# A change to a kernel

A Trainium2 kernel in raw Bass. Each change is traced through the code before it is run; then its result is given, and at the end why.

## The inputs

From the reference program:

~~~python
D_MODEL = 1024
BATCH = 1
SEQ = 1024
DEPTH = 1
CHUNK = 64
N_META = 16
D_MIX = D_MODEL
D_A = D_MIX // 2
HEAD_A = 64
H_A = D_A // HEAD_A
LORA_W = 64
LORA_A = 64
LORA_G = 128
DECAY_SCALE = math.exp(-0.5)
GN_EPS_A = 64e-5
D_B = D_MIX - D_A
H_B = 4
HEAD_B = D_B // H_B
ROPE_BASE = 10000.0
GN_EPS_B = 1e-5
P_A = 3 * D_A + LORA_W + LORA_A + LORA_G
P_B = 4 * D_B
P_IN = P_A + P_B
N_GROUPS = 4
EXPERTS_PER_GROUP = 8
N_EXPERTS = N_GROUPS * EXPERTS_PER_GROUP
TOP_K = 2
D_EXPERT = 512
MOE_BLOCK = 128
NORM_EPS = 1e-6
kernel_name = 'hybrid_rwkv7_retention_hmoe'
_drawn_inputs = setup_inputs
def setup_inputs(seed: int = 0) -> dict:
    key = jax.random.key(seed)
    ks = iter(jax.random.split(key, 32))
    f32 = jnp.float32
    nrm = lambda shape, scale: jax.random.normal(next(ks), shape, f32) * scale
    D = D_MODEL
    return {
        'x': nrm((BATCH, SEQ, D), 1.0),
        'meta_tokens': nrm((N_META, D), 1.0),
        'norm_mix': 1.0 + nrm((DEPTH, D), 0.02),
        'w_in': nrm((DEPTH, D, P_IN), D ** -0.5),
        'shift_mu': jax.random.uniform(next(ks), (DEPTH, P_A), f32, 0.1, 0.9),
        'decay_w0': jax.random.uniform(next(ks), (DEPTH, D_A), f32, -3.0, 3.0),
        'decay_up': nrm((DEPTH, LORA_W, D_A), 0.5 * LORA_W ** -0.5),
        'iclr_a0': nrm((DEPTH, D_A), 0.5),
        'iclr_up': nrm((DEPTH, LORA_A, D_A), 0.5 * LORA_A ** -0.5),
        'gate_up': nrm((DEPTH, LORA_G, D_A), LORA_G ** -0.5),
        'k_k': 0.85 + nrm((DEPTH, D_A), 0.05),
        'k_a': 1.0 + nrm((DEPTH, D_A), 0.05),
        'r_k': nrm((DEPTH, D_A), 0.1),
        'ln_w_a': 1.0 + nrm((DEPTH, D_A), 0.02),
        'ln_b_a': nrm((DEPTH, D_A), 0.02),
        'gn_w_b': 1.0 + nrm((DEPTH, D_B), 0.02),
        'w_out': nrm((DEPTH, D_MIX, D), D_MIX ** -0.5),
        'norm_ffn': 1.0 + nrm((DEPTH, D), 0.02),
        'router_group_w': nrm((DEPTH, D, N_GROUPS), D ** -0.5),
        'router_group_b': nrm((DEPTH, N_GROUPS), 0.01),
        'router_expert_w': nrm((DEPTH, D, N_EXPERTS), D ** -0.5),
        'router_expert_b': nrm((DEPTH, N_EXPERTS), 0.01),
        'moe_w_gate': nrm((DEPTH, N_EXPERTS, D, D_EXPERT), D ** -0.5),
        'moe_w_up': nrm((DEPTH, N_EXPERTS, D, D_EXPERT), D ** -0.5),
        'moe_w_down': nrm((DEPTH, N_EXPERTS, D_EXPERT, D), D_EXPERT ** -0.5),
        'norm_final': 1.0 + nrm((D,), 0.02),
    }
def setup_inputs(seed=0):
    import zlib
    import numpy as np
    out = dict(_drawn_inputs(seed))
    spreads = {}
    factors = {'k_k': 12.132,
     'ln_w_a': 11.381,
     'ln_b_a': 12.337,
     'gn_w_b': 9.553,
     'router_group_b': 19.445,
     'router_expert_b': 21.707,
     'norm_final': 7.85,
     'norm_ffn': 3.857}
    for name, (base, spread) in spreads.items():
        noise = np.random.default_rng([zlib.crc32(name.encode()), seed]).standard_normal(out[name].shape)
        drawn = base * np.exp(spread * noise) if base else spread * noise
        out[name] = __import__('jax').numpy.asarray(drawn.astype(out[name].dtype))
    for name, factor in factors.items():
        out[name] = (out[name] * factor).astype(out[name].dtype)
    return out
~~~

## The kernel

This version passes the check below. Parts that the changes do not touch are left out, as marked.

~~~python
from contextlib import ExitStack
import math
import numpy as np
import concourse.bass as bass
from concourse import mybir
F32, F32R, I32 = mybir.dt.float32, mybir.dt.float32r, mybir.dt.int32
ACT = mybir.ActivationFunctionType
ALU = mybir.AluOpType
X = mybir.AxisListType.X
P = 128
D = 1024
KD = D // P
SEQ = 1024
N_META = 16
NT = SEQ // P + 1
PAD = P - N_META
ROWS = NT * P
C = 64
DA, HA, HEAD_A = 512, 8, 64
DB, HB, HEAD_B = 512, 4, 128
PA, PB = 3 * DA + 256, 4 * DB
# ... lines 22 to 24 left out
N_GROUPS, PER_GROUP, NE = 4, 8, 32
NR = N_GROUPS + NE
DE = 512
KE = DE // P
# ... lines 29 to 31 left out
NBLK = NE + EXTRA
# ... lines 33 to 46 left out
def shape_constants():
# ... lines 48 to 68 left out
    scale = HEAD_B ** -0.5
    rel = t - s
    c["ret_mask"] = np.concatenate([np.where(rel >= 0, np.exp(g * np.maximum(rel, 0)), 0.0) * scale for g in lg], 1)
    c["q_decay"] = np.exp(lg[None, :] * (s + 1))
    c["k_decay"] = np.exp(lg[None, :] * (C - 1 - s)) * scale
# ... lines 74 to 91 left out
        self.i, self.after = i, after
# ... lines 93 to 96 left out
def layer(nc, d, out):
    with ExitStack() as top:
        sems = {}
        def sem(name):
            if name not in sems:
                sems[name] = nc.alloc_semaphore(name=name)
            return sems[name]
# ... lines 104 to 107 left out
        def tile(stack, name, shape, dt=F32):
            return stack.enter_context(nc.sbuf_tensor(name, shape, dt))
        scr = lambda name, shape, dt=F32: nc.dram_tensor(name, shape, dt, kind="Internal").ap()
        z_dram = scr("z_rows", (ROWS + 1, PIN))
        h2_dram = scr("h2_rows", (ROWS, D))
        u2_dram = scr("u2_rows", (ROWS, D))
        y_dram = scr("y_slots", (NBLK * P, D))
# ... lines 115 to 118 left out
        half = tile(top, "minus_half", [P, 8])
# ... lines 120 to 124 left out
        def two_names(stack, name, shape, dt, other, other_shape, other_dt=F32):
            at = -(-nc.sbuf_base // 32) * 32
            first = tile(stack, name, shape, dt)
            assert nc.sbuf_base == at + 4 * math.prod(shape[1:])
            return first, nc.alloc_sbuf_tensor_at(other, other_shape, other_dt, offset=at)
        with ExitStack() as mixing:
            row_params, norm_work = two_names(mixing, "row_params", [P, len(ROW_PARAMS), DA], F32,
                                              "norm_work", [P, 4, D])
            rows = {n: row_params[:, i, :] for i, n in enumerate(ROW_PARAMS)}
            gain_ffn = tile(mixing, "norm_ffn_rows", [P, D])
            router_b = tile(mixing, "router_b", [P, NR])
            w_out, router_w = tile(mixing, "w_out", [P, KD, D]), tile(mixing, "router_w", [P, KD, NR])
# ... lines 137 to 141 left out
def project(nc, d, env):
    sem, tile, ps, ident, z_dram, consts, half = (env[k] for k in ("sem", "tile", "ps", "ident", "z_dram", "consts", "half"))
    y_dram, two_names, norm_work, rows, gain_ffn, router_b, w_out, router_w = (env[k] for k in (
        "y_dram", "two_names", "norm_work", "rows", "gain_ffn", "router_b", "w_out", "router_w"))
    with ExitStack() as s:
        u_hi = tile(s, "u_hi", [P, KD, ROWS], F32R)
        u_lo = tile(s, "u_lo", [P, KD, ROWS], F32R)
        h_in = [norm_work[:, b, :] for b in range(2)]
        u = [norm_work[:, 2 + b, :] for b in range(2)]
        gain = tile(s, "norm_mix_rows", [P, D])
        stat = tile(s, "stat", [P, 3, 2])
        shape = [P, KD, GROUP_COLS]
        w_lo, w_raw = zip(*(two_names(s, f"w_lo{b}", shape, F32R, f"w_raw{b}", shape) for b in range(2)))
# ... lines 155 to 164 left out
        with nc.Block() as block:
            @block.sync
            def _(sp):
# ... lines 168 to 171 left out
                sp.dma_start(gain[:], d["norm_mix"].partition_broadcast(P)).then_inc(sem("gain_loaded"), 16)
                sp.wait_ge(sem("h0_zeroed"), 1)
                sp.dma_start(h_in[0][PAD:P, :], d["meta_tokens"]).then_inc(sem("h_loaded0"), 16)
                sp.dma_start(h_in[1], x[0:P, :]).then_inc(sem("h_loaded1"), 16)
                sp.dma_start(consts[:], d["consts"]).then_inc(sem("consts_loaded"), 16)
                sp.dma_start(w_raw[0][:], w_view[:, :, 0:GROUP_COLS]).then_inc(sem("w_loaded0"), 16)
                for t in range(2, NT):
                    sp.wait_ge(sem("u_ready"), t - 1)
                    sp.dma_start(h_in[t % 2], x[(t - 1) * P:t * P, :]).then_inc(sem(f"h_loaded{t % 2}"), 16)
# ... lines 181 to 189 left out
                params = [(w_out[:, k, :], d["w_out"][k * P:(k + 1) * P, :]) for k in range(KD)]
                params += [(rows[name], d[name].partition_broadcast(P)) for name in ROW_PARAMS]
                params += [
                    (gain_ffn[:], d["norm_ffn"].partition_broadcast(P)),
                    (router_b[:, 0:N_GROUPS], d["router_group_b"].partition_broadcast(P)),
                    (router_b[:, N_GROUPS:NR], d["router_expert_b"].partition_broadcast(P)),
                    (router_w[:, :, 0:N_GROUPS], d["router_group_w"].rearrange("(k p) n -> p k n", p=P)),
                    (router_w[:, :, N_GROUPS:NR], d["router_expert_w"].rearrange("(k p) n -> p k n", p=P))]
                assert EXTRA % (NGRP // 2 - 1) == 0
                zero_share = EXTRA // (NGRP // 2 - 1)
                def group(g, b, n, last):
# ... lines 201 to 206 left out
                    for t in range(NT):
                        store(g, t)
                        if last:
                            for dst, src in params[t::NT]:
                                sp.dma_start(dst, src).then_inc(sem("mix_params"), 16)
                        elif b == 1 and t < zero_share:
                            sp.dma_start(y_dram[bass.ds((n * zero_share + NE + t) * P, P), :], zero_row
# ... lines 214 to 219 left out
            def _(act):
                def square(t):
# ... lines 222 to 226 left out
                    act.activation(u[b], h_in[b], ACT.Square, scale=D ** -0.5,
                                   accum_out=stat[:, 0, b:b + 1]).then_inc(sem("mean_square"), 1)
# ... lines 229 to 266 left out
            def _(pool):
                pool.memset(half[:], -0.5).then_inc(sem("half_ready"), 1)
                pool.wait_ge(sem("half_ready"), 1)
                for t in range(NT):
                    b = t % 2
                    pool.wait_ge(sem("mean_eps"), t + 1)
                    pool.tensor_tensor(stat[:, 2, b:b + 1], stat[:, 1, b:b + 1], half[:, 0:1], ALU.pow
                                       ).then_inc(sem("rstd_ready"), 1)
            @block.vector
            def _(dve):
                dve.memset(h_in[0], 0.0).then_inc(sem("h0_zeroed"), 1)
                dve.wait_ge(sem("gain_loaded"), 16)
                def norm(t):
# ... lines 280 to 284 left out
                    dve.scalar_tensor_tensor(u[b], h_in[b], stat[:, 2, b:b + 1], gain[:], ALU.mult, ALU.mult
# ... lines 286 to 313 left out
            def _(pe):
                pe.wait_ge(sem("consts_loaded"), 16)
                def turn(t):
# ... lines 317 to 320 left out
                    for k in range(KD):
# ... lines 322 to 324 left out
                def products(g, b, t):
# ... lines 326 to 328 left out
                    for k in range(KD):
                        for a, w, n3 in ((u_hi, w_hi, 0), (u_hi, w_lo, 1), (u_lo, w_hi, 2)):
                            mm = pe.matmul(acc, a[:, k, t * P:(t + 1) * P], w[b][:, k, :],
                                           start=(k == 0 and n3 == 0), stop=(k == KD - 1 and n3 == 2))
# ... lines 333 to 349 left out
def mix(nc, d, env):
    sem, tile, ps, ident, cst = (env[k] for k in ("sem", "tile", "ps", "ident", "cst"))
    rows, gain, router_b, w_out, router_w = (env[k] for k in ("rows", "gain_ffn", "router_b", "w_out", "router_w"))
    z_dram, h2_dram, u2_dram, consts, half, logits = (
        env[k] for k in ("z_dram", "h2_dram", "u2_dram", "consts", "half", "logits"))
    with ExitStack() as s:
        def sb(name, *shape):
            return tile(s, name, [P, *shape])
        mu = sb("mu", PA)
        lora_up, gate_up = sb("lora_up", DA), sb("gate_up", DA)
        z_cur, z_prev, z_ret = sb("z_cur", PA), sb("z_prev", PA), sb("z_ret", PB)
        rot, h_in = sb("rot", 2 * C), sb("h_res", D)
# ... lines 362 to 367 left out
        after_pair, turned_pair = sb("after_pair", D), sb("turned_pair", D)
        k_h, b_h = after_pair[:, 0:DA], after_pair[:, DA:D]
        k_t, b_t = turned_pair[:, 0:DA], turned_pair[:, DA:D]
# ... lines 371 to 384 left out
        z_cos, z_sin, qk = sb("z_cos", D), sb("z_sin", D), sb("qk", D)
# ... lines 386 to 392 left out
        u2_t = h_in[:].rearrange("p (k t) -> p k t", t=P)
# ... lines 394 to 397 left out
        def parity(ap):
            return ap.rearrange("p (q a c) -> p a q c", a=2, c=C)
        def bank_pair(b, at=0):
            return ps[:, b:b + 2, at:at + 256].rearrange("p a (q c) -> p a q c", c=C)
        def all_heads(mask):
            return mask.unsqueeze(1).to_broadcast([P, HA, C])
        def all_pairs(mask):
            return mask.unsqueeze(1).unsqueeze(1).to_broadcast([P, 2, 4, C])
        def run(eng, body):
            body(Turn(0, 1))
            with eng.Fori(2, NT) as v_:
                body(Turn(v_ - 1, v_))
            body(Turn(NT - 1, NT))
        def at(t, n=P):
            return slice(t.i * n, (t.i + 1) * n) if isinstance(t.i, int) else bass.ds(t.i * n, n)
# ... lines 413 to 423 stand in the diff
                    sp.dma_start(h2_dram[bass.ds((n - 1) * P, P), :], h2[:]).then_inc(sem("h2_stored"), 16)
                    sp.wait_ge(sem("u2_ready"), n)
                    sp.dma_start(u2_dram[bass.ds((n - 1) * P, P), :], u2[:]).then_inc(sem("u2_stored"), 16)
                def body(t):
                    if t.has_before:
                        sp.wait_ge(sem("zs_ready"), t.i)
                        sp.wait_ge(sem("zs_k_ready"), t.i)
                    sp.dma_start(z_cur[:], z_dram[bass.ds(t.i * P + 1, P), 0:PA]).then_inc(sem("z_cur_loaded"), 16)
                    sp.dma_start(z_prev[:], z_dram[bass.ds(t.i * P, P), 0:PA]).then_inc(sem("z_prev_loaded"), 16)
                    if t.has_before:
                        sp.wait_ge(sem("mixed_b_ready"), t.i)
                    sp.dma_start(z_ret[:], z_dram[bass.ds(t.i * P + 1, P), PA:PIN]).then_inc(sem("z_ret_loaded"), 16)
                    sp.dma_start(rot[:], d["rotation"][bass.ds(t.i * P, P), :]).then_inc(sem("rot_loaded"), 16)
                    if isinstance(t.i, int) and t.i == 0:
                        sp.dma_start(h_in[PAD:P, :], d["meta_tokens"]).then_inc(sem("h_res_loaded"), 16)
                    else:
                        store(t.i)
                        sp.wait_ge(sem("router_done"), t.i)
                        sp.dma_start(h_in[:], d["x"][bass.ds((t.i - 1) * P, P), :]).then_inc(sem("h_res_loaded"), 16)
# ... lines 443 to 447 left out
            def _(pool):
                for ap in (state[0], memory[0]):
                    pool.memset(ap[:], 0.0).then_inc(sem("states_zeroed"), 1)
                pool.wait_ge(sem("mu_loaded"), 16)
                def head_a_rstd(n):
                    pool.wait_ge(sem("head_a_rstd_in"), n)
                    pool.tensor_tensor(stat[:, 4, :], stat[:, 3, :], half[:, 0:HA], ALU.pow).then_inc(sem("head_a_rstd"), 1)
                def h2_rstd(n):
                    pool.wait_ge(sem("h2_rstd_in"), n)
                    pool.tensor_tensor(stat[:, 7, 1:2], stat[:, 7, 0:1], half[:, 0:1], ALU.pow).then_inc(sem("h2_rstd"), 1)
                def r_and_v(ap):
                    return ap[:, 0:4 * DA].rearrange("p (a c) -> p a c", c=2 * DA)[:, :, 0:DA]
                def body(t):
# ... lines 461 to 464 left out
                    pool.tensor_tensor(z_prev[:], z_prev[:], mu[:], ALU.mult).then_inc(sem("shift_scaled"), 1)
# ... lines 466 to 474 left out
                    pool.tensor_tensor(stat[:, 1, :], stat[:, 0, :], half[:, 0:HA], ALU.pow).then_inc(sem("kk_rnorm"), 1)
# ... lines 476 to 489 left out
                    zq = z_ret[:, 0:D].rearrange("p (h c) -> p h c", c=C)
# ... lines 491 to 497 left out
                    pool.wait_ge(sem("z_cos_ready"), t.after)
                    pool.wait_ge(sem("z_sin_ready"), t.after)
                    pool.tensor_tensor(halves(qk)[:, :, 0, :], halves(z_cos)[:, :, 0, :], halves(z_sin)[:, :, 1, :],
                                       ALU.subtract).then_inc(sem("rot_first"), 1)
                    pool.tensor_tensor(halves(qk)[:, :, 1, :], halves(z_sin)[:, :, 0, :], halves(z_cos)[:, :, 1, :],
                                       ALU.add).then_inc(sem("qk_ready"), 1)
                    pool.wait_ge(sem("rot_first"), t.after)
                    pool.wait_ge(sem("qk_ready"), t.after)
                    pool.tensor_tensor(heads(k_dec[:], HB), heads(qk[:, DB:D], HB), per_head(cst("k_decay"), HB), ALU.mult
                                       ).then_inc(sem("k_dec_ready"), 1)
                    pool.wait_ge(sem("head_b_rstd_in"), t.after)
                    pool.tensor_tensor(stat[:, 6, 0:HB], stat[:, 5, 0:HB], half[:, 0:HB], ALU.pow).then_inc(sem("head_b_rstd"), 1)
                run(pool, body)
                head_a_rstd(NT)
# ... lines 512 to 517 stand in the diff
                    act.activation(mixed_t[:, 0:4, :], ps[:, 3, :], ACT.Copy).then_inc(sem("mixed_t0_ready"), 1)
                def mean_square(n):
                    act.wait_ge(sem("h2_ready"), n)
                    act.activation(z0[:].rearrange("p a c -> p (a c)"), h2[:], ACT.Square,
                                   scale=D ** -0.5, accum_out=stat[:, 7, 2:3]).then_inc(sem("h2_mean_square"), 1)
                def u2_t0(n):
                    act.wait_ge(sem("u2_turned0"), n)
                    act.activation(u2_t[:, 0:4, :], ps[:, 6, :], ACT.Copy).then_inc(sem("u2_t0_ready"), 1)
                def body(t):
                    act.wait_ge(sem("lora_turned"), t.after)
                    act.activation(lora_t[0:C, :], ps[0:C, 4, 0:P], ACT.Tanh).then_inc(sem("lora_tanh"), 1)
                    act.activation(lora_t[C:P, :], ps[C:P, 4, 0:P], ACT.Copy).then_inc(sem("lora_t_ready"), 1)
                    act.activation(gate_t[:], ps[:, 4, P:2 * P], ACT.Tanh, scale=0.5).then_inc(sem("gate_tanh"), 1)
                    act.wait_ge(sem("decay_in"), t.after)
                    act.activation(log_w[:], log_w[:], ACT.Tanh, scale=0.5).then_inc(sem("decay_tanh"), 1)
                    act.wait_ge(sem("iclr_in"), t.after)
                    act.activation(iclr[:], iclr[:], ACT.Tanh, scale=0.5).then_inc(sem("iclr_tanh"), 1)
# ... lines 535 to 538 left out
                    act.activation(e_neg[:], ps[:, 0, :], ACT.Exp, scale=-1.0).then_inc(sem("e_neg_ready"), 1)
# ... lines 540 to 568 left out
                    act.activation(ret_gate[:], z_ret[:, 3 * DB:4 * DB], ACT.Tanh, scale=0.5).then_inc(sem("ret_tanh"), 1)
# ... lines 570 to 592 left out
            def _(dve):
                dve.memset(h_in[:], 0.0).then_inc(sem("h_res_zeroed"), 1)
                dve.wait_ge(sem("states_zeroed"), 2)
                OWN, OWN_END = 28, 8
                def centre(y_, n, tmp_, mean, var, done):
                    w = DA // n
                    done(dve.tensor_reduce(mean, heads(y_[:], n), X, ALU.add))
                    done(dve.tensor_scalar(mean, mean, 1.0 / w, None, ALU.mult, ALU.bypass))
# ... lines 601 to 603 left out
                def end_steps(n):
# ... lines 605 to 623 left out
                    def residual():
                        dve.wait_ge(sem("h_res_loaded"), n * 16)
                        dve.wait_ge(sem("proj_done"), n)
                        dve.tensor_tensor(h2[:], h_in[:], ps[:, 6:8, :].rearrange("p a c -> p (a c)"), ALU.add).then_inc(sem("h2_ready"), 1)
                    def mean_eps():
                        dve.wait_ge(sem("h2_mean_square"), n)
                        dve.tensor_scalar(stat[:, 7, 0:1], stat[:, 7, 2:3], 1e-6, None, ALU.add, ALU.bypass).then_inc(sem("h2_rstd_in"), 1)
                    def norm():
                        dve.wait_ge(sem("h2_ready"), n)
                        dve.wait_ge(sem("h2_rstd"), n)
                        dve.scalar_tensor_tensor(u2[:], h2[:], stat[:, 7, 1:2], gain[:], ALU.mult, ALU.mult).then_inc(sem("u2_ready"), 1)
# ... lines 635 to 637 left out
                    def logits_of():
# ... lines 639 to 641 left out
                        assert n_own[0] == OWN_END, n_own[0]
                    return centre_a, gate_a, residual, mean_eps, norm, u2_t1, logits_of
                def body(t):
# ... lines 645 to 672 left out
                    dve.tensor_scalar(stat[:, 0, :], stat[:, 0, :], 1e-24, None, ALU.max, ALU.bypass).then_inc(sem("kk_rnorm_in"), 1)
# ... lines 674 to 782 left out
                    assert n_own[0] == OWN, n_own[0]
# ... lines 784 to 787 left out
            def _(pe):
                pe.wait_ge(sem("lora_up_loaded"), 16 * 3)
                def turn4(bank, src):
                    for j in range(4):
                        tr = pe.transpose(ps[:, bank, j * P:(j + 1) * P], src[:, j * P:(j + 1) * P], ident)
# ... lines 793 to 834 left out
                def end_steps(n, lead):
# ... lines 836 to 849 left out
                    def turn_u2():
# ... lines 851 to 853 left out
                        turn4(7, u2[:, 512:D]).then_inc(sem("u2_turned1"), 1)
                    def route():
# ... lines 856 to 858 left out
                        for k_ in range(KD):
                            mm = pe.matmul(ps[:, 6, 0:NR], u2_t[:, k_, :], router_w[:, k_, :], start=(k_ == 0), stop=(k_ == KD - 1))
                        mm.then_inc(sem("router_done"), 1)
                    return retention_rows, turn_rwkv_rows, rwkv_rows, turn_u2, route
                def body(t):
# ... lines 864 to 874 left out
                    full(0, lora_t[0:C, :], lora_up[0:C, :]).then_inc(sem("decay_up_done"), 1)
                    full(1, lora_t[C:P, :], lora_up[C:P, :]).then_inc(sem("iclr_up_done"), 1)
# ... lines 877 to 880 left out
                    full(4, gate_t[:], gate_up[:]).then_inc(sem("gate_up_done"), 1)
# ... lines 882 to 892 left out
                    full(5, cst("after"), log_w[:]).then_inc(sem("after_done"), 1)
# ... lines 894 to 961 left out
                    turn4(7, qk[:, DB:D]).then_inc(sem("kr_turned"), 1)
# ... lines 963 to 1053 left out
                retention_rows(0)
                retention_rows(1)
                turn_rwkv_rows()
                rwkv_rows()
                turn_u2()
                route()
def dispatch_and_experts(nc, d, out, env):
    sem, tile, ps, ident, cst = (env[k] for k in ("sem", "tile", "ps", "ident", "cst"))
    two_names = env["two_names"]
    h2_dram, u2_dram, y_dram, slot_row_dram, half, logits, free_sems = (
        env[k] for k in ("h2_dram", "u2_dram", "y_dram", "slot_row_dram", "half", "logits", "free_sems"))
    NTR = NT - 1
    BIG = 1e30
    with ExitStack() as outer:
        slots = tile(outer, "slots", [P, 2, NTR], I32)
# ... lines 1069 to 1074 stand in the diff
        wg_v = d["moe_w_gate"].rearrange("e (k p) n -> e p k n", p=P)
        wu_v = d["moe_w_up"].rearrange("e (k p) n -> e p k n", p=P)
        wd_v = d["moe_w_down"].rearrange("e (k p) n -> e p k n", p=P)
        def one(view, e):
            return (view[e:e + 1] if isinstance(e, int) else view[bass.ds(e, 1)]).rearrange("a p k n -> p (a k) n")
        with ExitStack() as s:
            def sb(name, *shape, dt=F32):
                return tile(s, name, [P, *shape], dt)
            g_max, g_pick, g_hot, g_exp = sb("g_max", NTR), sb("g_pick", NTR, N_GROUPS), sb("g_hot", NTR, N_GROUPS), sb("g_exp", NTR, N_GROUPS)
            g_prob, e_max, e_gap, e_ratio = sb("g_prob", NTR), sb("e_max", 2, NTR), sb("e_gap", NTR), sb("e_ratio", NTR)
            e_log, e_pick = sb("e_log", 2, NTR, NE), sb("e_pick", NTR, NE)
            hot, load, rank = sb("hot", 2, NTR, NE), sb("load", NTR + 1, NE), sb("rank", NTR, NE)
            both = sb("both", NTR, NE)
            count, over, more, more_before, more_end, base_gap = (sb(n, NE) for n in (
                "count", "over_unused", "more", "more_before", "more_end", "base_gap"))
            cmp_t, cmp_e, cmp_b = sb("cmp_t", NE, 8), sb("cmp_e", NE, NE), sb("cmp_b", EXTRA, NE)
            blk = sb("blk", EXTRA)
            r_of, s_of, g_of = sb("r_of", NTR), sb("s_of", NTR), sb("g_of", NTR)
            slot_f = sb("slot_f", 2, NTR)
            row_id = sb("row_id", NTR, dt=I32)
            row_f = sb("row_f", NTR)
# ... lines 1096 to 1099 left out
            with nc.Block() as block:
                @block.vector
                def _(dve):
# ... lines 1103 to 1111 left out
                    def tt(dst, a, b, op, name=None):
                        step(dve.tensor_tensor(dst, a, b, op), name)
                    def red(dst, a, op, name=None):
                        step(dve.tensor_reduce(dst, a, X, op), name)
                    def over_last(ap, w):
                        return ap.unsqueeze(2).to_broadcast([P, NTR, w])
                    def first_of_max(dst, pick, top, values, prio, w):
                        red(top, values, ALU.max)
                        tt(pick, values, over_last(top, w), ALU.is_equal)
                        tt(pick, pick, prio.unsqueeze(1).to_broadcast([P, NTR, w]), ALU.mult)
                        red(s_of[:], pick, ALU.max)
                        tt(dst, pick, over_last(s_of[:], w), ALU.is_equal)
# ... lines 1124 to 1131 left out
                    tt(e_log[:, 0].rearrange("p t (g e) -> p t g e", g=N_GROUPS), el.rearrange("p t (g e) -> p t g e", g=N_GROUPS),
                       g_pick[:].unsqueeze(3).to_broadcast([P, NTR, N_GROUPS, PER_GROUP]), ALU.add)
# ... lines 1134 to 1140 left out
                    step(dve.tensor_scalar(e_gap[:], e_ratio[:], 1.0, None, ALU.add, ALU.bypass))
                    tt(g_prob[:], g_prob[:], e_gap[:], ALU.mult)
                    step(dve.reciprocal(weight[:, 0], g_prob[:]))
                    tt(weight[:, 1], weight[:, 0], e_ratio[:], ALU.mult)
                    tt(both[:], hot[:, 0], hot[:, 1], ALU.add)
                    step(dve.memset(load[:, 0], 0.0))
                    for j in range(NTR):
                        tt(load[:, j + 1], load[:, j], both[:, j], ALU.add, "load_ready" if j == NTR - 1 else None)
                    dve.wait_ge(sem("rank_done"), 1)
                    step(dve.tensor_copy(rank[:].rearrange("p t e -> p (t e)"), ps[:, 0, 0:NTR * NE]))
# ... lines 1151 to 1161 left out
                    step(dve.tensor_scalar(blk[:], blk[:], float(NE - 1), None, ALU.min, ALU.bypass))
# ... lines 1163 to 1167 left out
                    for j in range(2):
                        for dst, table in ((r_of, rank[:]), (s_of, cst("slot_base").unsqueeze(1).to_broadcast([P, NTR, NE])),
                                           (g_of, base_gap[:].unsqueeze(1).to_broadcast([P, NTR, NE]))):
                            tt(e_pick[:], hot[:, j], table, ALU.mult)
                            red(dst[:], e_pick[:], ALU.add)
                        tt(s_of[:], s_of[:], r_of[:], ALU.add)
                        step(dve.tensor_scalar(r_of[:], r_of[:], float(P), None, ALU.is_ge, ALU.bypass))
# ... lines 1175 to 1188 left out
                def _(pe):
                    pe.wait_ge(sem("load_ready"), 1)
                    flat = lambda ap: ap.rearrange("p t e -> p (t e)")
                    pe.matmul(ps[:, 0, 0:NTR * NE], cst("before"), flat(both[:]), start=True, stop=False)
                    pe.matmul(ps[:, 0, 0:NTR * NE], cst("ones"), flat(load[:, 0:NTR]), start=False, stop=True)
                    pe.matmul(ps[:, 1, 0:NE], cst("ones"), load[:, NTR], start=True, stop=True).then_inc(sem("rank_done"), 1)
# ... lines 1195 to 1197 left out
                def _(pool):
                    pool.iota(row_id[:], [[P, NTR]], base=P, channel_multiplier=1).then_inc(sem("row_id_ready"), 1)
# ... lines 1200 to 1202 left out
                    for j in range(2):
                        for t in range(NTR):
                            pool.indirect_dma_start(slot_row_dram, bass.IndirectOffsetOnAxis(ap=slots[:, j, t:t + 1], axis=0),
                                                    row_f[:, t:t + 1], None).then_inc(sem("slot_rows_stored"), 16)
                @block.sync
                def _(sp):
                    sp.wait_ge(sem("blank_ready"), 1)
                    sp.dma_start(slot_row_dram.rearrange("(b p) o -> p (b o)", p=P), blank[:],
                                 allow_slow_non_contiguous=True).then_inc(sem("blank_stored"), 16)
                    for e in range(2):
                        sp.dma_start(gate_raw[e][:], one(wg_v, e)).then_inc(sem("first_w_loaded"), 16)
                        sp.dma_start(up_raw[e][:], one(wu_v, e)).then_inc(sem("first_w_loaded"), 16)
                        sp.dma_start(down_raw[e][:], one(wd_v, e)).then_inc(sem("first_w_loaded"), 16)
                    sp.wait_ge(sem("slot_rows_stored"), 16 * 2 * NTR)
                    sp.dma_start(by_block[:], slot_row_dram.rearrange("(b p) o -> b (p o)", p=P)).then_inc(sem("by_block_loaded"), 16)
                    sp.wait_ge(sem("slot_row_ready"), 1)
                    sp.wait_ge(sem("first_w_loaded"), 16 * 6)
        free_sems()
# ... lines 1221 to 1228 stand in the diff
            x_hi, x_lo = (tile(s, n, [P, KD, P], F32R) for n in ("x_hi", "x_lo"))
            hid_hi, hid_lo = (tile(s, n, [P, KE, P], F32R) for n in ("hid_hi", "hid_lo"))
# ... lines 1231 to 1240 stand in the diff
                with eng.Fori(1, count // 2 - 1) as i:
                    body(2 * i, 0, i, False, False)
                    body(2 * i + 1, 1, i, False, False)
                body(count - 2, 0, count // 2 - 1, False, False)
                body(count - 1, 1, count // 2 - 1, False, True)
            def over_extra(eng, body):
                total = eng.value_load(extra[0:1, 0:1], min_val=0, max_val=EXTRA)
                with eng.If(total > 0):
                    with eng.Fori(1, total + 1) as n:
                        body(n)
            def is_first(e):
                return isinstance(e, int) and e == 0
            with nc.Block() as block:
                @block.sync
                def _(sp):
                    sp.dma_start(gain[:], d["norm_final"].partition_broadcast(P)).then_inc(sem("last_gain_loaded"), 16)
# ... lines 1257 to 1260 left out
                    def gate_up(e, b):
                        sp.wait_ge(sem("gate_done"), e - 1)
                        sp.dma_start(gate_raw[b][:], one(wg_v, e)).then_inc(sem(f"w_gate_loaded{b}"), 16)
                        sp.wait_ge(sem("up_done"), e - 1)
# ... lines 1265 to 1268 left out
                    gate_up(2, 0)
                    gate_up(3, 1)
                    down(2, 0)
                    with sp.Fori(2, NE // 2) as i:
                        gate_up(2 * i, 0)
                        down(2 * i - 1, 1)
                        gate_up(2 * i + 1, 1)
                        down(2 * i, 0)
                    down(NE - 1, 1)
                    def more(n):
                        sp.wait_ge(sem("down_done"), n + NE - 1)
                        sp.wait_ge(sem("up_done"), n + NE - 1)
                        e = sp.value_load(extra[0:1, bass.ds(n, 1)], min_val=0, max_val=NE - 1)
                        sp.dma_start(gate_raw[0][:], one(wg_v, e)).then_inc(sem("more_w_loaded"), 16)
                        sp.dma_start(up_raw[0][:], one(wu_v, e)).then_inc(sem("more_w_loaded"), 16)
                        sp.dma_start(down_raw[0][:], one(wd_v, e)).then_inc(sem("more_w_loaded"), 16)
                        sp.wait_ge(sem("y_evacuated"), n + NE)
                        sp.dma_start(y_dram[bass.ds((n + (NE - 1)) * P, P), :], y_out[0][:]).then_inc(sem("more_y_stored"), 16)
# ... lines 1287 to 1299 stand in the diff
                        if e >= 2:
                            pool.wait_ge(sem("x_turned"), e - 1)
                        pool.indirect_dma_start(x_rows[e % 2][:], None, u2_dram, bass.IndirectOffsetOnAxis(ap=slot_row[:, e:e + 1], axis=0)
                                                ).then_inc(sem(f"x_rows_loaded{e % 2}"), 16)
                    def low(name, e):
                        raw, lo, hi, cut = matrices[name]
                        pool.wait_ge(sem(f"{name}_hi_ready"), e + 1)
                        pool.tensor_tensor(lo[e % 2][:, cut:, :], raw[e % 2][:, cut:, :], hi[:, cut:, :].bitcast(F32),
                                           ALU.subtract).then_inc(sem(f"{name}_lo2_ready"), 1)
                    bring_x(0)
                    bring_x(1)
                    low("gate", 0)
                    for e in range(NE):
                        if e + 2 < NE:
                            bring_x(e + 2)
                        low("up", e)
                        if e >= 1:
                            low("down", e - 1)
                        if e + 1 < NE:
                            low("gate", e + 1)
                    low("down", NE - 1)
                    def more(n):
                        pool.wait_ge(sem("x_rows_loaded1"), 16 * NE // 2)
                        pool.wait_ge(sem("more_row_ready"), n)
                        pool.indirect_dma_start(x_rows[0][:], None, u2_dram, bass.IndirectOffsetOnAxis(ap=more_row[:, 0:1], axis=0)
                                                ).then_inc(sem("more_x_loaded"), 16)
                    over_extra(pool, more)
# ... lines 1327 to 1346 stand in the diff
                    def high(name, e, b):
                        raw, lo, hi, cut = matrices[name]
                        if not is_first(e):
                            act.wait_ge(sem(f"{name}_done"), e)
                        act.activation(hi[:], raw[b][:], ACT.Copy).then_inc(sem(f"{name}_hi_ready"), 1)
                    def turned_x(e):
                        act.wait_ge(sem("x_turned"), e + 1)
                        act.activation(x_hi[:], ps[:, 4:6, :].rearrange("p a (k t) -> p (a k) t", t=P), ACT.Copy
                                       ).then_inc(sem("x_hi_ready"), 1)
                    def gated(e):
                        act.wait_ge(sem("gate_done"), e + 1)
                        act.activation(act_t[:], ps[:, 0, :], ACT.Tanh, scale=0.5).then_inc(sem("act_t_ready"), 1)
                    def turned_hid(e):
                        act.wait_ge(sem("hid_turned"), e + 1)
                        act.activation(hid_hi[:], ps[:, 2, :].rearrange("p (k t) -> p k t", t=P), ACT.Copy
                                       ).then_inc(sem("hid_hi_ready"), 1)
                    def finish(e, b, n):
# ... lines 1364 to 1368 left out
                        act.dma_start(y_dram[bass.ds(e * P, P), :], y_out[b][:]).then_inc(sem(f"y_stored{b}"), 16)
# ... lines 1370 to 1390 left out
                    finish(NE - 2, 0, NE // 2 - 1)
                    act.wait_ge(sem("w_down_loaded1"), 16 * (NE // 2))
                    high("down", NE - 1, 1)
                    turned_hid(NE - 1)
                    finish(NE - 1, 1, NE // 2 - 1)
                    act.wait_ge(sem("y_stored0"), 16 * NE // 2)
                    def more(n):
                        e = n + (NE - 1)
                        act.wait_ge(sem("more_w_loaded"), n * 48)
                        for name in ("gate", "up", "down"):
                            high(name, e, 0)
                        turned_x(e)
                        gated(e)
                        turned_hid(e)
                        act.wait_ge(sem("down_done"), n + NE)
# ... lines 1406 to 1417 stand in the diff
                        raw, lo, hi, cut = matrices[name]
                        cut = None if whole else cut
                        dve.wait_ge(sem(f"{name}_hi_ready"), e + 1)
                        dve.tensor_tensor(lo[b][:, :cut, :], raw[b][:, :cut, :], hi[:, :cut, :].bitcast(F32),
                                          ALU.subtract).then_inc(sem(f"{name}_lo_ready"), 1)
                    def turned_x(e):
                        dve.wait_ge(sem("x_hi_ready"), e + 1)
                        dve.tensor_tensor(x_lo[:], ps[:, 4:6, :].rearrange("p a (k t) -> p (a k) t", t=P), x_hi[:].bitcast(F32),
                                          ALU.subtract).then_inc(sem("x_lo_ready"), 1)
                    def turned_hid(e):
                        dve.wait_ge(sem("hid_hi_ready"), e + 1)
                        dve.tensor_tensor(hid_lo[:], ps[:, 2, :].rearrange("p (k t) -> p k t", t=P), hid_hi[:].bitcast(F32),
                                          ALU.subtract).then_inc(sem("hid_lo_ready"), 1)
                    def half_hid(e):
                        dve.wait_ge(sem("act_t_ready"), e + 1)
# ... lines 1433 to 1435 left out
                    def whole_hid(e):
                        dve.wait_ge(sem("hid_half"), e + 1)
                        dve.wait_ge(sem("up_done"), e + 1)
# ... lines 1439 to 1446 left out
                            low("gate", e + 1, 1 - b)
                            turned_x(e + 1)
                        whole_hid(e)
                    low("gate", 0, 0)
                    turned_x(0)
                    run_pairs(dve, body, NE)
                    low("down", NE - 1, 1)
                    turned_hid(NE - 1)
                    def more(n):
                        e = n + (NE - 1)
                        dve.tensor_copy(more_row[:], slot_row[:, bass.ds(n + (NE - 1), 1)]).then_inc(sem("more_row_ready"), 1)
                        for name in ("gate", "up", "down"):
                            low(name, e, 0, whole=True)
                        turned_x(e)
                        half_hid(e)
# ... lines 1462 to 1484 stand in the diff
                        if not is_first(e):
                            pe.wait_ge(sem("x_hi_ready"), e)
                            pe.wait_ge(sem("x_lo_ready"), e)
                        for k in range(KD):
                            mm = pe.transpose(ps[:, 4 + k // 4, (k % 4) * P:(k % 4 + 1) * P], x_rows[b][:, k * P:(k + 1) * P], ident)
                        mm.then_inc(sem("x_turned"), 1)
                    def product(bank, a_hi, a_lo, hi, lo, ks, cols=slice(None)):
                        for k in range(ks):
                            for i, (a, w) in enumerate(((a_hi, hi), (a_hi, lo), (a_lo, hi))):
                                mm = pe.matmul(ps[:, bank, :], a[:, k, :], w[:, k, cols],
                                               start=(k == 0 and i == 0), stop=(k == ks - 1 and i == 2))
                        return mm
                    def gate(e, b):
                        pe.wait_ge(sem("x_hi_ready"), e + 1)
                        pe.wait_ge(sem("x_lo_ready"), e + 1)
# ... lines 1500 to 1503 left out
                        product(0, x_hi, x_lo, gate_hi, gate_lo[b], KD).then_inc(sem("gate_done"), 1)
                    def up(e, b):
# ... lines 1506 to 1509 left out
                        product(1, x_hi, x_lo, up_hi, up_lo[b], KD).then_inc(sem("up_done"), 1)
                    def turn_hid(e):
                        pe.wait_ge(sem("hid_ready"), e + 1)
                        for k in range(KE):
                            mm = pe.transpose(ps[:, 2, k * P:(k + 1) * P], hid[:, k * P:(k + 1) * P], ident)
                        mm.then_inc(sem("hid_turned"), 1)
                    def down(e, b):
# ... lines 1517 to 1522 left out
                        product(6, hid_hi, hid_lo, down_hi, down_lo[b], KE, slice(0, 512))
                        product(7, hid_hi, hid_lo, down_hi, down_lo[b], KE, slice(512, D)).then_inc(sem("down_done"), 1)
# ... lines 1525 to 1553 left out
_NAMES = ['x', 'meta_tokens', 'norm_mix', 'w_in', 'shift_mu', 'decay_w0', 'decay_up', 'iclr_a0', 'iclr_up', 'gate_up',
          'k_k', 'k_a', 'r_k', 'ln_w_a', 'ln_b_a', 'gn_w_b', 'w_out', 'norm_ffn', 'router_group_w', 'router_group_b',
          'router_expert_w', 'router_expert_b', 'moe_w_gate', 'moe_w_up', 'moe_w_down', 'norm_final']
def kernel(**inputs):
# ... lines 1558 to 1570 left out
    out = nc.dram_tensor("out_rows", (SEQ, D), F32, kind="ExternalOutput").ap()
    layer(nc, data, out)
    r = run_bass_kernel_spmd(nc, [{"in_" + n: a for n, a in arrays.items()}], core_ids=[0])
    return r.results[0]["out_rows"].reshape(1, SEQ, D)
~~~

## The check

Each version is built for the chip and then run in the instruction-level simulator with its race detector on. The run must end, and the outputs must be finite and agree with the reference within bounds. A version can fail by a data race, a semaphore race, a deadlock, NaN or inf, wrong values, a read of memory that it has not written, or a refusal by the build. The simulator fills memory that was never written with NaN and refuses most reads of bytes that still belong to an earlier tile.

## Change 1, to the kernel above

~~~diff
--- before.py
+++ after.py
@@ -413,11 +413,6 @@
         with nc.Block() as block:
             @block.sync
             def _(sp):
-                load = lambda dst, src: sp.dma_start(dst, src).then_inc(sem("lora_up_loaded"), 16)
-                sp.dma_start(mu[:], d["shift_mu"].partition_broadcast(P)).then_inc(sem("mu_loaded"), 16)
-                load(lora_up[0:C, :], d["decay_up"])
-                load(lora_up[C:P, :], d["iclr_up"])
-                load(gate_up[:], d["gate_up"])
                 sp.wait_ge(sem("h_res_zeroed"), 1)
                 def store(n):
                     sp.wait_ge(sem("h2_ready"), n)
@@ -512,6 +507,11 @@
                 h2_rstd(NT)
             @block.scalar
             def _(act):
+                load = lambda dst, src: act.dma_start(dst, src).then_inc(sem("lora_up_loaded"), 16)
+                act.dma_start(mu[:], d["shift_mu"].partition_broadcast(P)).then_inc(sem("mu_loaded"), 16)
+                load(lora_up[0:C, :], d["decay_up"])
+                load(lora_up[C:P, :], d["iclr_up"])
+                load(gate_up[:], d["gate_up"])
                 act.wait_ge(sem("consts_loaded"), 16)
                 def mixed_t0(n):
                     act.wait_ge(sem("mixed_turned0"), n)
@@ -1069,6 +1069,7 @@
         weight = tile(outer, "weight", [P, 2, NTR])
         slot_row = tile(outer, "slot_row", [P, NBLK], I32)
         extra = tile(outer, "extra", [1, 1 + EXTRA], I32)
+        rows_at = -(-nc.sbuf_base // 32) * 32
         gate_lo, gate_raw = zip(*(two_names(outer, f"gate_lo{b}", [P, KD, DE], F32R, f"gate_raw{b}", [P, KD, DE]) for b in range(2)))
         up_lo, up_raw = zip(*(two_names(outer, f"up_lo{b}", [P, KD, DE], F32R, f"up_raw{b}", [P, KD, DE]) for b in range(2)))
         down_lo, down_raw = zip(*(two_names(outer, f"down_lo{b}", [P, KE, D], F32R, f"down_raw{b}", [P, KE, D]) for b in range(2)))
@@ -1221,8 +1222,12 @@
         with ExitStack() as s:
             def sb(name, *shape):
                 return tile(s, name, [P, *shape])
-            gate_hi, last_rows = two_names(s, "gate_hi", [P, KD, DE], F32R, "last_rows", [P, 4, D])
-            up_hi, down_hi = tile(s, "up_hi", [P, KD, DE], F32R), tile(s, "down_hi", [P, KE, D], F32R)
+            h_at = -(-nc.sbuf_base // 32) * 32
+            gate_hi, up_hi = tile(s, "gate_hi", [P, KD, DE], F32R), tile(s, "up_hi", [P, KD, DE], F32R)
+            down_hi = tile(s, "down_hi", [P, KE, D], F32R)
+            assert NTR * D <= 2 * KD * DE and 2 * NTR * D <= 4 * KD * DE
+            h_in = nc.alloc_sbuf_tensor_at("h_last", [P, NTR, D], F32, offset=h_at)
+            y_in = nc.alloc_sbuf_tensor_at("y_last", [P, 2, NTR, D], F32, offset=rows_at)
             matrices = {"gate": (gate_raw, gate_lo, gate_hi, 6), "up": (up_raw, up_lo, up_hi, 6),
                         "down": (down_raw, down_lo, down_hi, 3)}
             x_rows = [sb(f"x_rows{b}", D) for b in range(2)]
@@ -1231,10 +1236,8 @@
             act_t, hid = sb("act_t", DE), sb("hid", DE)
             y_out = [sb(f"y_out{b}", D) for b in range(2)]
             more_row = tile(s, "more_row", [P, 1], I32)
-            y_in = [[last_rows[:, 2 * j + b, :] for b in range(2)] for j in range(2)]
-            h_in = [sb(f"h_last{b}", D) for b in range(2)]
             gain = sb("norm_final_rows", D)
-            rms = sb("rms", 3, 2)
+            rms = sb("rms", 3, NTR)
             def run_pairs(eng, body, count):
                 body(0, 0, 0, True, False)
                 body(1, 1, 0, False, False)
@@ -1287,13 +1290,10 @@
                         sp.wait_ge(sem("more_y_stored"), n * 16)
                     over_extra(sp, more)
                     sp.sem_inc(sem("more_over"), 1)
+                    sp.wait_ge(sem("up_done"), NE)
                     for t in range(NTR):
-                        b = t % 2
-                        if t >= 2:
-                            sp.wait_ge(sem("out_ready"), t - 1)
-                        sp.dma_start(h_in[b][:], h2_dram[(t + 1) * P:(t + 2) * P, :]).then_inc(sem(f"h_last_loaded{b}"), 16)
-                    sp.wait_ge(sem("out_stored0"), 16 * NTR // 2)
-                    sp.wait_ge(sem("out_stored1"), 16 * NTR // 2)
+                        sp.dma_start(h_in[:, t, :], h2_dram[(t + 1) * P:(t + 2) * P, :]).then_inc(sem(f"h_last_loaded{t}"), 16)
+                    sp.wait_ge(sem("out_stored"), 16 * NTR)
                 @block.gpsimd
                 def _(pool):
                     def bring_x(e):
@@ -1327,20 +1327,14 @@
                     pool.wait_ge(sem("y_stored0"), 16 * NE // 2)
                     pool.wait_ge(sem("y_stored1"), 16 * NE // 2)
                     pool.wait_ge(sem("more_over"), 1)
-                    def bring(t):
-                        b = t % 2
-                        if t >= 2:
-                            pool.wait_ge(sem(f"out_stored{b}"), 16 * (t // 2))
+                    for t in range(NTR):
                         for j in range(2):
-                            pool.indirect_dma_start(y_in[j][b], None, y_dram,
+                            pool.indirect_dma_start(y_in[:, j, t, :], None, y_dram,
                                                     bass.IndirectOffsetOnAxis(ap=slots[:, j, t:t + 1], axis=0)
-                                                    ).then_inc(sem(f"y_in_loaded{b}"), 16)
-                    bring(0)
+                                                    ).then_inc(sem(f"y_in_loaded{t}"), 16)
                     for t in range(NTR):
-                        if t + 1 < NTR:
-                            bring(t + 1)
                         pool.wait_ge(sem("rms_in"), t + 1)
-                        pool.tensor_tensor(rms[:, 2, t % 2:t % 2 + 1], rms[:, 1, t % 2:t % 2 + 1], half[:, 0:1], ALU.pow
+                        pool.tensor_tensor(rms[:, 2, t:t + 1], rms[:, 1, t:t + 1], half[:, 0:1], ALU.pow
                                            ).then_inc(sem("rms_ready"), 1)
                 @block.scalar
                 def _(act):
@@ -1406,12 +1400,14 @@
                         act.activation(y_out[0][:], ps[:, 6:8, :].rearrange("p a c -> p (a c)"), ACT.Copy).then_inc(sem("y_evacuated"), 1)
                     over_extra(act, more)
                     for t in range(NTR):
-                        b = t % 2
                         act.wait_ge(sem("h3_ready"), t + 1)
-                        act.activation(y_in[0][b], h_in[b][:], ACT.Square, scale=D ** -0.5, accum_out=rms[:, 0, b:b + 1]
+                        act.activation(y_in[:, 0, t, :], h_in[:, t, :], ACT.Square, scale=D ** -0.5, accum_out=rms[:, 0, t:t + 1]
                                        ).then_inc(sem("last_mean_square"), 1)
-                        act.wait_ge(sem("out_ready"), t + 1)
-                        act.dma_start(out[t * P:(t + 1) * P, :], y_in[1][b]).then_inc(sem(f"out_stored{b}"), 16)
+                        if t >= 1:
+                            act.wait_ge(sem("out_ready"), t)
+                            act.dma_start(out[(t - 1) * P:t * P, :], y_in[:, 1, t - 1, :]).then_inc(sem("out_stored"), 16)
+                    act.wait_ge(sem("out_ready"), NTR)
+                    act.dma_start(out[(NTR - 1) * P:NTR * P, :], y_in[:, 1, NTR - 1, :]).then_inc(sem("out_stored"), 16)
                 @block.vector
                 def _(dve):
                     def low(name, e, b, whole=False):
@@ -1462,23 +1458,26 @@
                         whole_hid(e)
                         turned_hid(e)
                     over_extra(dve, more)
-                    for t in range(NTR):
-                        b = t % 2
-                        c = rms[:, :, b]
-                        dve.wait_ge(sem(f"h_last_loaded{b}"), 16 * (t // 2 + 1))
-                        dve.wait_ge(sem(f"y_in_loaded{b}"), 32 * (t // 2 + 1))
+                    def add_rows(t):
+                        dve.wait_ge(sem(f"h_last_loaded{t}"), 16)
+                        dve.wait_ge(sem(f"y_in_loaded{t}"), 32)
                         for j in range(2):
-                            dve.scalar_tensor_tensor(h_in[b][:], y_in[j][b], weight[:, j, t:t + 1], h_in[b][:], ALU.mult, ALU.add
+                            dve.scalar_tensor_tensor(h_in[:, t, :], y_in[:, j, t, :], weight[:, j, t:t + 1], h_in[:, t, :], ALU.mult, ALU.add
                                                      ).then_inc(sem("h3_ready" if j else "h3_first"), 1)
                             dve.wait_ge(sem("h3_ready" if j else "h3_first"), t + 1)
+                    def last_norm(t):
+                        dve.wait_ge(sem("rms_ready"), t + 1)
+                        dve.scalar_tensor_tensor(y_in[:, 1, t, :], h_in[:, t, :], rms[:, 2, t:t + 1], gain[:], ALU.mult, ALU.mult
+                                                 ).then_inc(sem("out_ready"), 1)
+                    dve.wait_ge(sem("last_gain_loaded"), 16)
+                    add_rows(0)
+                    for t in range(NTR):
                         dve.wait_ge(sem("last_mean_square"), t + 1)
-                        dve.tensor_scalar(rms[:, 1, b:b + 1], rms[:, 0, b:b + 1], 1e-6, None, ALU.add, ALU.bypass
+                        dve.tensor_scalar(rms[:, 1, t:t + 1], rms[:, 0, t:t + 1], 1e-6, None, ALU.add, ALU.bypass
                                           ).then_inc(sem("rms_in"), 1)
-                        dve.wait_ge(sem("rms_ready"), t + 1)
-                        if t == 0:
-                            dve.wait_ge(sem("last_gain_loaded"), 16)
-                        dve.scalar_tensor_tensor(y_in[1][b], h_in[b][:], rms[:, 2, b:b + 1], gain[:], ALU.mult, ALU.mult
-                                                 ).then_inc(sem("out_ready"), 1)
+                        if t + 1 < NTR:
+                            add_rows(t + 1)
+                        last_norm(t)
                 @block.tensor
                 def _(pe):
                     def turn_x(e, b):
~~~

### Trace

1. Hunks in the diff's order.
   - Sync queue of `mix`: the `mu`, `lora_up` and `gate_up` loads leave it (`mu_loaded`, `lora_up_loaded`).
   - Scalar queue of `mix`: the same four DMAs now stand before its `consts_loaded` wait.
   - `rows_at` is taken just before `gate_lo0`.
   - `last_rows` goes. `h_last` `[P,8,1024]` is named at `h_at` and `y_last` `[P,2,8,1024]` at `rows_at`. The two old `h_last` tiles go.
   - `rms` grows from `[P,3,2]` to `[P,3,8]`.
   - Sync end: a new `up_done >= NE` wait, eight loads on `h_last_loaded{t}`, and a last wait on `out_stored`.
   - Pool end: sixteen gathers on `y_in_loaded{t}`, with no `out_stored` waits, then the pow loop.
   - Scalar end: squares per `t`, each store one trip late, a single `out_stored`.
   - Vector end: `add_rows(t+1)` placed before `last_norm(t)`.

2. Parameter loads. Do the consumers still meet the same counts? Pool has `pool.wait_ge(sem("mu_loaded"), 16)`, from one DMA. PE has `pe.wait_ge(sem("lora_up_loaded"), 16 * 3)`, from three DMAs, which is their full total, so no partial mix of the three can satisfy it. The Trainium skill's DMA page says that DMAs issued from SP or ACT are both HWDGE; these are plain copies with no cast, so the new issuer is legal. Scalar then waits for `consts_loaded`, issued in `project`, so it depends on nothing that is waiting for these loads. `load` is only a lambda, local to each queue's function.

3. Sizes of the aliases. `gate_hi` is 8*512*4 = 16384 bytes per partition, and so is `up_hi`. `h_last` is 8*1024*4 = 32768 bytes, exactly those two. It stops short of `down_hi`. `y_last` is 2*8*1024*4 = 65536 bytes, which is `gate_lo0`, `gate_lo1`, `up_lo0` and `up_lo1` at 16384 each; `down_lo` is not reached. Both starts use the rounding to 32 bytes that `two_names` asserts, and all sizes are multiples of 32, so there are no gaps. The diff's own assertion holds with equality: 8192 <= 8192 and 16384 <= 16384. The space total falls: 8192 bytes of old `h_last` tiles go and `rms` grows by 72.

4. Is `gate_hi` or `up_hi` still in use when Sync writes `h_in`? First the case with no extra blocks. `sp.wait_ge(sem("up_done"), NE)` needs 32 increments, the last from `up(31)`. That product reads `up_hi`; ACT wrote it before, and Vector and Pool must have read it to make `up_lo[1]`, which the product consumes. PE's own waits in `up` and `gate` are left out.
   `gate_hi` is read by `gate(31)`. The call order in PE's body is left out too, but gate is defined and served first everywhere visible. The Trainium skill's tensor engine page says that matmuls complete in program order, so `up_done` covers an earlier gate product. ACT writes `gate_hi` only in `high`, whose last index without extras is 31. `down(31)` may still run, but it uses `down_hi` and `down_lo`, outside `h_last`.

5. With extras, say two. Sync runs `more(1)` and `more(2)` before the new wait. In `more(2)`, `sp.wait_ge(sem("y_evacuated"), n + NE)` asks for 34. ACT gives that increment after `act.wait_ge(sem("down_done"), n + NE)`, so PE has finished the extra gate, up and down products. The new wait for 32 is then already met, but program order on Sync makes the `h_in` writes come after that evacuation. No stale reader of the high parts remains.

6. Do the gathers hit live `gate_lo` or `up_lo` bytes? Pool first waits for `y_stored0` and `y_stored1` at 256 each and for `more_over` at 1. The store of block 31 follows its evacuation after `down(31)`, so every gate and up product is over, as are the raw DMAs and the subtractions that fed them. For extras, `sp.sem_inc(sem("more_over"), 1)` follows `more_y_stored`, which follows `y_evacuated`; this covers `gate_lo[0]`, `up_lo[0]` and the raw names over them. The same waits order the `y_dram` writes before the gather reads.

7. Removed waits. Old `bring` waited for `out_stored{b}` because two slots were reused. Now each `t` has its own `y_in[:, 0:2, t, :]`, written by gathers once. Sync's old `out_ready` wait protected two `h_in` slots; each `h_in[:, t, :]` is now loaded once. Nothing is reused, so those waits have nothing left to protect. Sixteen gathers can be outstanding, of 128 rows each; the earlier block's scatter likewise queues 2*8 indirect DMAs of 128 rows with no wait between. The Trainium skill gives the ring carveout, but no count that these gathers would exceed.

8. Vector trips. Before the loop: `last_gain_loaded` 16, then `add_rows(0)` waits for `h_last_loaded0` 16 and `y_in_loaded0` 32, which is both gathers in full. `h3_first` reaches 1 before the second operation reads `h_in[:,0,:]`; `h3_ready` reaches 1.
   - t=0: `last_mean_square` 1, write `rms[:,1,0]`, `rms_in` 1, then `add_rows(1)` brings `h3_ready` to 2, then `last_norm(0)` waits for `rms_ready` 1.
   - t=4: `last_mean_square` 5, `rms_in` 5, `add_rows(5)` gives `h3_ready` 6, `rms_ready` 5, `out_ready` 5.
   - t=7: no add; `rms_ready` 8, `out_ready` 8.

9. Can ACT and Vector block each other? ACT at t=1 wants `h3_ready` 2, which Vector gives before it waits for `rms_ready` 1. ACT squares tile 1, then waits for `out_ready` 1; Vector gives it once Pool has answered `rms_in` 1. At t=7 ACT waits for `h3_ready` 8 and later `out_ready` 7; Vector reaches `last_norm(6)` without needing square 7. The final `out_ready` 8 needs `last_mean_square` 8, already given. Pool has issued every gather before its first `rms_in` wait, so it never holds back a load. No cycle appears.

10. Hazards on the rows. ACT's square overwrites `y_in[:,0,t,:]`; its `h3_ready` wait follows both adds, so Vector has read it. `last_norm` overwrites `y_in[:,1,t,:]`, which the second add read; Vector waited for its own `h3_ready`. The store of tile t-1 reads after `out_ready` t, and nothing writes it later. Each `rms` column goes ACT to Vector to Pool to Vector, with a semaphore at each turn. Could `out_stored` be met early? Eight stores give 128 and the only printed wait is for 16*8, so all must land. The arithmetic and operands per tile are unchanged; all are fp32 in SBUF.

11. Names: `h_last_loaded0..7` and `y_in_loaded0..7` replace two of each, and one `out_stored` replaces two, about 11 semaphores more after `free_sems()`. The total is not printed, but the 256 on the core, of which some are reserved, leave room for the few dozen visible names.

12. Weighing. The riskiest new access is the `h_in` load over `gate_hi` and `up_hi` while `down(31)` runs; `sp.wait_ge(sem("up_done"), NE)` closes it, with `y_evacuated` doing so for extras. The leftover doubt is PE's unprinted order of gate and up. No fault was found, so a pass is the likely result.

Verdict before the run: it passes the check (chance of passing: 88 in 100).

### Result

The version passed the check.

## Why change 1 passed

A near version failed with a semaphore race:

~~~text
SemaphoreRace: DVE (I-6159) waits for semaphore $115 h_last_loaded0 >= 16, which can be met by SP (I-5335) (incremented it to 16) and also by SP (I-5341) (incremented it to 64): on hardware the wait may pass after either.
~~~

From that version to this one:

~~~diff
--- before.py
+++ after.py
@@ -1293,5 +1293,5 @@
                     sp.wait_ge(sem("up_done"), NE)
                     for t in range(NTR):
-                        sp.dma_start(h_in[:, t, :], h2_dram[(t + 1) * P:(t + 2) * P, :]).then_inc(sem(f"h_last_loaded{t % 2}"), 16)
+                        sp.dma_start(h_in[:, t, :], h2_dram[(t + 1) * P:(t + 2) * P, :]).then_inc(sem(f"h_last_loaded{t}"), 16)
                     sp.wait_ge(sem("out_stored"), 16 * NTR)
                 @block.gpsimd
@@ -1332,5 +1332,5 @@
                             pool.indirect_dma_start(y_in[:, j, t, :], None, y_dram,
                                                     bass.IndirectOffsetOnAxis(ap=slots[:, j, t:t + 1], axis=0)
-                                                    ).then_inc(sem(f"y_in_loaded{t % 2}"), 16)
+                                                    ).then_inc(sem(f"y_in_loaded{t}"), 16)
                     for t in range(NTR):
                         pool.wait_ge(sem("rms_in"), t + 1)
@@ -1460,6 +1460,6 @@
                     over_extra(dve, more)
                     def add_rows(t):
-                        dve.wait_ge(sem(f"h_last_loaded{t % 2}"), 16 * (t // 2 + 1))
-                        dve.wait_ge(sem(f"y_in_loaded{t % 2}"), 32 * (t // 2 + 1))
+                        dve.wait_ge(sem(f"h_last_loaded{t}"), 16)
+                        dve.wait_ge(sem(f"y_in_loaded{t}"), 32)
                         for j in range(2):
                             dve.scalar_tensor_tensor(h_in[:, t, :], y_in[:, j, t, :], weight[:, j, t:t + 1], h_in[:, t, :], ALU.mult, ALU.add
~~~

The likeliest break was the counting of loads, not the reuse of memory. The old kernel shared one semaphore per parity, but `sp.wait_ge(sem("out_ready"), t - 1)` kept tile t's load from issuing until tile t-2 was finished, and Pool's `out_stored` wait did the same for the gathers. The change removes both waits, so eight loads and sixteen gathers can be in flight together.

What keeps this right is one name per tile: `h_last_loaded{t}` receives only 16 and `y_in_loaded{t}` only 32, and `add_rows` waits for those full totals. The single `out_stored` is safe because its only printed wait asks for 16 * 8 = 128, the whole total.

The near version kept `t % 2`. Tiles 0, 2, 4 and 6 then raise `h_last_loaded0` to 64 with no wait between them. The message names SP I-5335 (to 16) and I-5341 (to 64) against DVE's wait for 16; I-5341 is likely tile 6, six loads later. The gathers had the same pattern; the message does not name them.

The rule stands in the message and in the Trainium skill's DMA page: DMAs in flight that share a semaphore can fill one another's count, so each in-flight slot needs its own where a wait asks for less than their full total. Neither version was run on a chip.

The trace in hindsight. The forecast was right. Step 8 decided it, by matching `h_last_loaded0` 16 and `y_in_loaded0` 32 with one load and two gathers, and step 10 did the same for `out_stored` at 128. Step 7 weighed the removed waits only as guards of reused slots; it did not ask what they did for the shared counts, which is the risk that the near version met. Steps 4 and 12 rested on PE's unprinted order of gate and up; the pass settles that for the simulator. The pass likewise settles there the gather depth of step 7 and the semaphore total of step 11.

To carry over. When slots are widened so that waits between successive DMAs can go, check whether those waits also kept one DMA at a time on each completion semaphore. If so, keep that order, give each in-flight tile its own semaphore, or wait only for the full total.
